# A change to a kernel

A Trainium2 kernel in raw Bass. Each change is traced through the code before it is run; then its result is given, and at the end why.

## The inputs

From the reference program:

~~~python
D_MODEL = 1024
BATCH = 1
SEQ = 1024
DEPTH = 1
GRID_W = 64
HEAD_DIM = 64
D_MIX = D_MODEL
A_HEADS = 8
A_KV_HEADS = 2
B_HEADS = 8
A_WIDTH = A_HEADS * HEAD_DIM
A_KV_WIDTH = A_KV_HEADS * HEAD_DIM
B_WIDTH = B_HEADS * HEAD_DIM
SPLITS = (A_WIDTH, A_KV_WIDTH, A_KV_WIDTH, A_WIDTH, B_WIDTH, B_WIDTH, B_WIDTH, B_WIDTH)
D_IN = sum(SPLITS)
Q_BLOCK = 128
AXIS_DIM = HEAD_DIM // 2
ROPE_PAIRS = AXIS_DIM // 2
ROPE_THETA = 10000.0
NA_KH = 8
NA_KW = 16
NA_COL_BLOCK = 16
NA_BAND = NA_COL_BLOCK + NA_KW
EPS = 1e-6
A_HEAD_DIM = 64
A_WIDTH_2 = A_HEADS * A_HEAD_DIM
DECAY_LORA = 64
ICLR_LORA = 64
DECAY_SCALE = 0.6065306597
GN_EPS = 64e-5
QK_NOPE_DIM = 64
QK_ROPE_DIM = 32
V_HEAD_DIM = 64
Q_LORA_RANK = 256
KV_LORA_RANK = 128
B_WIDTH_2 = B_HEADS * V_HEAD_DIM
NORM_EPS = 1e-6
N_BRANCHES = 2
SHIFT_COLS = 3 * A_WIDTH_2 + DECAY_LORA + ICLR_LORA
IN_COLS = SHIFT_COLS + A_WIDTH_2 + Q_LORA_RANK + KV_LORA_RANK + QK_ROPE_DIM + B_WIDTH_2 + N_BRANCHES * D_MODEL
def setup_inputs(seed=0):
    out = dict(first_inputs(seed))
    for name, value in second_inputs(seed + 1).items():
        if name != "x":
            out[name + "_2"] = value
    return out
def setup_inputs(seed=0):
    import zlib
    import numpy as np
    out = dict(_drawn_inputs(seed))
    spreads = {}
    factors = {'norm_gain': 8.0,
     'q_norm_a': 8.0,
     'k_norm_a': 8.0,
     'na_rpb': 8.0,
     'b_gate_2': 8.0,
     'k_k_2': 49.144,
     'gn_bias_2': 58.593,
     'g_q_2': 8.0,
     'g_kv_2': 7.947,
     'w0_2': 3.376,
     'w_decay_up_2': 6.012,
     'w_iclr_up_2': 2.888,
     'k_a_2': 8.0,
     'gn_gain_2': 8.0}
    for name, (base, spread) in spreads.items():
        noise = np.random.default_rng([zlib.crc32(name.encode()), seed]).standard_normal(out[name].shape)
        drawn = base * np.exp(spread * noise) if base else spread * noise
        out[name] = __import__('jax').numpy.asarray(drawn.astype(out[name].dtype))
    for name, factor in factors.items():
        out[name] = (out[name] * factor).astype(out[name].dtype)
    return out
~~~

## The kernel

This version passes the check below. Parts that the changes do not touch are left out, as marked.

~~~python
from contextlib import ExitStack
import numpy as np
import concourse.bass as bass
from concourse import mybir
F = mybir.dt.float32
R = mybir.dt.float32r
I32 = mybir.dt.int32
ALU = mybir.AluOpType
ACT = mybir.ActivationFunctionType
X = mybir.AxisListType.X
KB = 1024
T = 1024
# ... lines 13 to 17 left out
C_MD, C_MS, C_MI, C_MDT, C_MOT, C_I64, C_INV, C_ONE2 = 512, 576, 640, 704, 768, 832, 896, 912
# ... lines 19 to 29 left out
def constants():
# ... lines 31 to 34 left out
    same = (p[:, None] // 64) == (p[None, :] // 64)
# ... lines 36 to 41 left out
    c[:, C_MD:C_MD + 64] = (s < t) & blk
    c[:, C_MS:C_MS + 64] = s < t
    c[:, C_MI:C_MI + 64] = s <= t
    c[:, C_MDT:C_MDT + 64] = (t < s) & blk
    c[:, C_MOT:C_MOT + 64] = (t < s) & ~blk
# ... lines 47 to 54 left out
    ang = np.concatenate([ar, ar, ac, ac], 1).astype(np.float64)
    sign = np.where((np.arange(64) // 16) % 2 == 0, -1.0, 1.0)
    c[:, C_COS:C_COS + 512] = np.cos(ang).reshape(8, 128, 64).transpose(1, 0, 2).reshape(128, 512)
# ... lines 58 to 63 stand in the diff
        self.sem, self.engine, self.step, self.n, self.at = sem, engine, step, 0, {}
    def up(self, key):
        self.n += self.step
        self.mark(key)
        if self.engine is not None:
            self.engine.last = (self.sem, self.n)
        return self.step
# ... lines 71 to 73 left out
        self.at[key] = self.n
    def __getitem__(self, key):
        return self.sem, (self.at[key] if Event.tables_known else self.at.get(key, 0))
class Engine:
    def __init__(self):
        self.last, self.at = None, {}
    def end(self, phase):
        self.at[phase] = self.last
# ... lines 82 to 89 left out
class Waits:
    def __init__(self, engine):
        self.engine, self.seen = engine, {}
    def wait_ge(self, sem, value):
        if Event.tables_known and value and self.seen.get(id(sem), 0) < value:
            self.seen[id(sem)] = value
            self.engine.wait_ge(sem, value)
def bc(ap, dim, n):
    shape = list(ap.shape)
    shape.insert(dim, n)
    return ap.unsqueeze(dim).to_broadcast(shape)
def tile128(i):
    return slice(128 * i, 128 * i + 128)
def half512(half):
    return slice(512 * half, 512 * half + 512)
def build(nc, a, out):
    ctx = ExitStack()
    with ctx:
        EVENTS = []
        def event(name, engine=None, step=1):
# ... lines 110 to 118 left out
        PE, ACTE, DVE, POOL = Engine(), Engine(), Engine(), Engine()
        EVERY = (PE, ACTE, DVE, POOL)
        ps_all = ctx.enter_context(nc.psum_tensor("ps", [128, 4096], F))
        banks = [ps_all[:, 512 * i:512 * (i + 1)] for i in range(8)]
        ALL = tuple(range(8))
        HIGH = tuple(range(6))
        where = {}
        def psum(key):
            return banks[where.get(key, 0)]
        RA, RW, RC, RS, W0 = 0, 64 * KB, 104 * KB, 108 * KB, 114 * KB
        AH = sb([128, 8, T], R, RA)
        AL = sb([128, 8, T], R, RA + 32 * KB)
        WST = sb([128, 2048], F, RW)
        WHI = [sb([128, 2048], R, RW + (8 + 8 * i) * KB) for i in range(2)]
        WLO = [sb([128, 2048], R, RW + (24 + 8 * i) * KB) for i in range(2)]
# ... lines 134 to 184 left out
        TU, CU_, MP = 256, 4, 2
# ... lines 186 to 241 left out
        def mask(col, n):
            return bc(cst(col, 64), 1, n)
# ... lines 244 to 311 left out
        d_y = [landing(f"y{n}") for n in range(2)]
# ... lines 313 to 318 left out
        prep_mm, turn_tr, gram_mm, inv_mm, plan_mm, chain_mm, norm_mm, lat_tr = by(
# ... lines 320 to 322 left out
        qk_hi, v_out, g_out, dense_out, prep_a, inv_a, plan_a, norm_a, lat_a, merge_a = by(
# ... lines 324 to 326 left out
        qk_lo, mixed_v, resid_v, prep_v, gram_v, inv_v, plan_v, chain_v, norm2_v, lat_v, merge_v = by(
# ... lines 328 to 377 left out
        HEADS = ((512, 2), (0, 4), (256, 4))
# ... lines 379 to 412 left out
        STAGE_US, NAT_US, INV_US, CHAIN_US, NORM_US, LOAD_US, OFFSET = 0.94, 0.61, 0.57, 0.67, 0.54, 8, 18
# ... lines 414 to 490 left out
        def pe_program(e, w):
            held = [[] for _ in range(8)]
            rot = [0]
            def bank_at(key, b, *emptied):
                for ev, k in held[b]:
                    w.wait_ge(*ev[k])
                held[b] = list(emptied)
                where[key] = b
                return banks[b]
# ... lines 500 to 644 left out
            def band_scores(m):
# ... lines 646 to 650 left out
                for x, (q, k) in enumerate(((QH, KH), (QL, KH), (QH, KL))):
                    for s in range(2):
                        pr = slice(64 * s, 64 * s + 64)
# ... lines 654 to 732 left out
            def dense(il):
                for what, key, k in dense_walk(il, wt):
                    if what == "pause":
                        yield
                    elif what == "mm":
# ... lines 738 to 753 left out
                        if key[0] == "c":
                            i = 4 * key[2] + key[3]
                            dst = ps[:, 0:wplan[b][2]]
                            (lh, ll), (rh, rl) = (AH[:, k, tile128(i)], AL[:, k, tile128(i)]), (hi[:, k, :], lo[:, k, :])
                        else:
                            dst = ps
                            (lh, ll), (rh, rl) = ((hi[:, k, tile128(key[2])], lo[:, k, tile128(key[2])]),
                                                  (AH[:, k, half512(key[3])], AL[:, k, half512(key[3])]))
                        e.matmul(dst, lh, rh, start=k == 0, stop=False)
                        e.matmul(dst, lh, rl, start=False, stop=False)
                        m = e.matmul(dst, ll, rh, start=False, stop=k == 7)
                        if k == 7:
                            m.then_inc(dense_mm.sem, dense_mm.up(key))
            slot_turn = [0, 0]
            def unit(il, u):
# ... lines 769 to 771 left out
                AR, BK, BHN, KHN, VNN = S.AR, S.BK, S.BHN, S.KHN, S.VNN
                ARB, AKT, RKT = S.GM
                ND, NDT, NOT, B4, B6 = S.CH
                B3, B5 = S.NB[:, :, 0, :], S.NB[:, :, 1, :]
                ZA_, ZB_ = S.ZZ
                cols = slice(TU * h, TU * h + TU)
                def mine(key, *emptied):
                    slot_turn[n] += 1
                    return bank_at((u, key), 3 * n + slot_turn[n] % 3, *emptied)
                def head_sums(sq, ready, key):
                    ps = mine(key, (norm2_v, (u, key, "mean")))
                    w.wait_ge(*ready)
                    for m in range(MP):
                        i = e.matmul(ps[:, 2 * m:2 * m + 2], sq[:, tile128(m)], cst(C_ONE2, 2), start=True, stop=True)
                    i.then_inc(prep_mm.sem, prep_mm.up((u, key)))
                def head_spread(key, emptied):
                    w.wait_ge(*prep_p[u, key, "spread"])
                    ps = mine((key, "spread"), emptied)
                    for m in range(MP):
# ... lines 791 to 796 left out
                for p0, name in ((0, "decay"), (64, "rate")):
                    ps = mine(name, (prep_a, (u, name)))
# ... lines 799 to 801 left out
                    m = e.matmul(ps[:, 0:TU], LW[p0:p0 + 64, tile128(j)], WA[p0:p0 + 64, cols], start=True, stop=True)
# ... lines 803 to 812 left out
                def turn(name, src, *ready):
                    ps = mine(("turn", name), (prep_a, (u, "turn", name)))
                    for r in ready:
                        w.wait_ge(*r)
                    for m in range(MP):
                        s = AR[:, 0, 2 * m:2 * m + 2, :].rearrange("p c t -> p (c t)") if name == "a" else src[:, tile128(m)]
# ... lines 819 to 821 left out
                turn("v", S.FV[:, 1:TU + 1], prep_v[u, "v1"])
# ... lines 823 to 826 left out
                ps = mine("bonus", (prep_v, (u, "bonus")))
                w.wait_ge(*prep_v[u, "bo"])
                m = e.matmul(ps[:, 0:TU], cst(C_BLK, 128), TM[:, :], start=True, stop=True)
                m.then_inc(prep_mm.sem, prep_mm.up((u, "bonus")))
                if u + 2 < NU:
                    for s in range(3):
# ... lines 833 to 845 stand in the diff
                    if s == 0:
                        grams("t", 64, lambda pr, c: AR[pr, 0, c, :], lambda pr, c: BK[pr, c, 0, :], "not")
                    yield INV_US
                def blocks(key, lhs, rhs, *emptied):
                    ps = mine(key, *emptied)
                    for x in range(CU_):
                        for q in range(2):
                            pq = slice(64 * q, 64 * q + 64)
                            i = e.matmul(ps[pq, 64 * x:64 * x + 64], lhs(pq, x), rhs(pq, x), start=True, stop=True)
# ... lines 855 to 865 stand in the diff
                w.wait_ge(*inv_a[u, "n2"])
                w.wait_ge(*inv_v[u, "n2t"])
                blocks("n4", whole(B4), whole(B3), (inv_a, (u, "n4")))
                blocks("n4t", whole(B3), whole(B4), (inv_v, (u, "n4t")))
                yield INV_US
                w.wait_ge(*prep_p[u, "d1"])
# ... lines 872 to 875 left out
                blocks("n8t", whole(ND), whole(NDT), (inv_a, (u, "n8t")))
                yield INV_US
                w.wait_ge(*inv_v[u, "d2"])
                blocks("d3", whole(NDT), whole(B6), (inv_v, (u, "d3")))
# ... lines 880 to 884 left out
                def full(key, lhs, rhs):
                    ps = mine(key, (inv_v, (u, key)))
# ... lines 887 to 892 stand in the diff
                w.wait_ge(*prep_a[u, "turn", "a"])
                full("z", S.BD, ZA_)
# ... lines 895 to 900 left out
                W_ = lambda x, pq, m: ZA_[pq, MP * x + m, 0:64]
                U_ = lambda x, pq, m: ZA_[pq, MP * x + m, 64:128]
                H_ = lambda buf: (lambda x, pq, m: buf[pq, m, 64 * x:64 * x + 64])
# ... lines 904 to 910 stand in the diff
                        for pairs in (((0, 0), (1, 1)), ((0, 1), (1, 0))):
# ... lines 912 to 918 stand in the diff
                il.need("z", j)
                while il.units < u:
                    yield 0
                yb = bank_at((u, "yb"), 3 * n + 2, (chain_v, (u, "y")))
                for c in range(CU_):
                    cur = c % 2
                    if c:
                        w.wait_ge(*chain_v[u, c - 1])
                    elif h:
# ... lines 928 to 934 stand in the diff
                        m = e.matmul(sp[64:128, 0:64], S.MTS[64:128, c, :], S2[64:128, cur, :], start=True, stop=True)
                        m.then_inc(chain_mm.sem, chain_mm.up((u, "state", c)))
                    e.matmul(yb[0:64, 64 * c:64 * c + 64], S2[0:64, cur, :], S.QSS[0:64, c, :], start=True, stop=True)
                    m = e.matmul(yb[64:128, 64 * c:64 * c + 64], S2[64:128, cur, :], S.QSS[64:128, c, :], start=True, stop=True)
                    m.then_inc(chain_mm.sem, chain_mm.up((u, "y", c)))
# ... lines 940 to 942 left out
                ps = mine("center", (norm2_v, (u, "yc")))
                w.wait_ge(*chain_v[u, "y"])
                m = e.matmul(ps[:, 0:TU], cst(C_BLKM, 128), S.YT[:, :], start=True, stop=True)
# ... lines 946 to 1033 left out
            def latent_value(x):
                n0, n1, i, c = m_pair(x)
                pts = [m_place(n)[3] for n in (n0, n1)]
                ob = bank_at(("ot", M_Z + x), 7, (attn_v, ("latent", x)))
                if i > 3:
                    w.wait_ge(*prob_lo[M_Z + n1, 0])
                w.wait_ge(*prob_hi[M_Z + n1, int(i > 3)])
# ... lines 1041 to 1093 left out
        def act_program(e, w):
# ... lines 1095 to 1126 left out
            def rope_squares(i, n):
                c0, heads = HEADS[n]
# ... lines 1129 to 1133 left out
            for n in range(3):
                wt.enter()
                c0 = (512, 0, 256)[n]
# ... lines 1137 to 1251 left out
            def band_turned(m):
                for s in range(2):
                    w.wait_ge(*prob_tr[m, s])
                    e.activation(PBN[m % 3][s][:, :], psum(("t", m, s))[:, 0:384], ACT.Copy).then_inc(prob_hi.sem, prob_hi.up((m, s)))
            def band_value(m):
# ... lines 1257 to 1259 left out
                e.activation(GTT[m % 2][:, :], psum(("ot", m))[:, 128:256], ACT.Copy).then_inc(value_t.sem, value_t.up(m))
            def mixed_part(i):
                w.wait_ge(*attn_v[15, "out"])
                w.wait_ge(*dense_mm["q", 3, 1])
                e.activation(AH[:, 0:4, tile128(i)], QKV[:, i, 0:512].rearrange("p (k c) -> p k c", c=128), ACT.Copy).then_inc(tile_hi.sem, tile_hi.up(("m", i)))
            def band_part(p, r):
                w.wait_ge(*attn_v[B_Z + 8 * p + 4 * r + 3, "out"])
                w.wait_ge(*dense_mm["q", 3, 1])
                e.activation(by_band(AH[:, 4 + p, half512(r)]), banded(MIXT[:, p, half512(r)]), ACT.Copy).then_inc(tile_hi.sem, tile_hi.up(("b", p, r)))
# ... lines 1269 to 1272 left out
            for p in range(4):
                wt.enter()
                for x, (what, half) in enumerate(QK):
                    wt.tick(24)
                    w.wait_ge(*dense_mm[what, p, half])
                    if what == "q":
                        e.activation(banded(QH[:, half512(half)]), by_band(psum(("band", what, p, half))), ACT.Copy).then_inc(
                            qk_hi.sem, qk_hi.up((what, p, half)))
                    else:
                        e.activation(KH[:, half512(half)], psum(("band", what, p, half)), ACT.Copy, scale=0.125).then_inc(qk_hi.sem, qk_hi.up((what, p, half)))
# ... lines 1283 to 1336 left out
            def dense(il):
                for what, key, k in dense_walk(il, wt):
                    if what == "pause":
                        yield
                    elif what == "out":
                        if key == ("c", 1, 0, 2):
                            for t, dst in enumerate((SINT, COST)):
                                w.wait_ge(*lat_v["angle", t])
                                e.activation(dst[:, :, :], dst[:, :, :], ACT.Sin).then_inc(lat_a.sem, lat_a.up(("sin", t)))
# ... lines 1346 to 1356 left out
                        e.activation(o, i, ACT.Copy).then_inc(dense_out.sem, dense_out.up(key))
            def unit(il, u):
# ... lines 1359 to 1361 left out
                ND, NDT, NOT, B4, B6 = S.CH
                B3 = S.NB[:, :, 0, :]
                ZA_ = S.ZZ[0]
                before = u - 2
                if u < 2:
                    for s in range(3):
# ... lines 1368 to 1375 stand in the diff
                    w.wait_ge(*prep_mm[u, name])
                    e.activation(dst[:, :], psum((u, name))[:, 0:TU], ACT.Sigmoid, bias=vec(bias, j)).then_inc(prep_a.sem, prep_a.up((u, name)))
# ... lines 1378 to 1392 left out
                def turn(name):
                    w.wait_ge(*turn_tr[u, name])
                    pv = psum((u, ("turn", name)))[:, 0:TU].rearrange("p (m c) -> p m c", c=128)
                    if name == "a":
                        e.activation(ZA_[:, 0:MP, 0:64], pv[:, :, 0:64], ACT.Copy)
                        e.activation(ZA_[:, MP:2 * MP, 0:64], pv[:, :, 64:128], ACT.Copy).then_inc(prep_a.sem, prep_a.up((u, "turn", "a")))
                    else:
                        e.activation({"b": S.BHN, "k": S.KHN, "v": S.VNN}[name][:, :, :], pv, ACT.Copy).then_inc(prep_a.sem, prep_a.up((u, "turn", name)))
# ... lines 1401 to 1412 left out
                def blocks_out(key, dst):
                    w.wait_ge(*inv_mm[u, key])
                    pv = psum((u, key))[:, 0:64 * CU_].rearrange("p (x c) -> p x c", x=CU_)
                    e.activation(dst, pv, ACT.Copy).then_inc(inv_a.sem, inv_a.up((u, key)))
# ... lines 1417 to 1422 left out
                w.wait_ge(*prep_p[u, "d1"])
                w.wait_ge(*inv_mm[u, "n4t"])
                blocks_out("n4", ND[:, :, :])
# ... lines 1426 to 1433 left out
                pv = psum((u, "f"))[:, 0:64 * CU_].rearrange("p (x c) -> p x c", x=CU_)
                for q in range(2):
                    pq = slice(64 * q, 64 * q + 64)
                    e.activation(S.BF[pq, :, 64 * q:64 * q + 64], pv[pq], ACT.Copy).then_inc(inv_a.sem, inv_a.up((u, "f", q)))
                yield INV_US
                for it in range(3):
                    yield INV_US
# ... lines 1441 to 1450 stand in the diff
                e.activation(S.ZAT[:, :], S.ZAT[:, :], ACT.Silu).then_inc(plan_a.sem, plan_a.up((u, "za")))
                while il.units < u:
# ... lines 1453 to 1460 left out
                e.activation(E1[:, :], S.YT[:, :], ACT.Square).then_inc(norm_a.sem, norm_a.up((u, "yc2")))
# ... lines 1462 to 1464 left out
            def late():
                for _ in range(LANDED):
                    yield
                for x in range(4):
                    w.wait_ge(*d_cn[x // 2]["all"])
                    two = slice(2 * x, 2 * x + 2)
# ... lines 1471 to 1486 left out
            for h in range(4):
                w.wait_ge(*prep_v["wa shift", h])
                e.activation(WA[0:64, TU * h:TU * h + TU], slots[h % 2].FR[0:64, 1:TU + 1], ACT.Tanh).then_inc(prep_a.sem, prep_a.up(("wa", h)))
# ... lines 1490 to 1500 left out
            def keys(j, half):
                w.wait_ge(*dense_mm["km", j, half])
                w.wait_ge(*lat_v["km", j, half])
                e.activation(KTM[0:64, 2 * j + 1, half512(half)], psum(("km", j, half))[64:128, :], ACT.Copy).then_inc(lat_a.sem, lat_a.up(("km", j, half)))
            for j, half in KEYS_FIRST:
                keys(j, half)
            def turn_queries(i):
                w.wait_ge(*lat_tr["qt", i, 1])
                e.activation(QTM[:, 4:8, tile128(i)], psum(("qt", i, 1))[0:96, :].rearrange("p (h c) -> p h c", c=128), ACT.Copy).then_inc(
                    lat_a.sem, lat_a.up(("qt", i, 1)))
            wt.enter()
            for i in range(NT):
                for g in range(2):
# ... lines 1514 to 1516 left out
                    e.activation(QN[i % 2][:, 384 * g:384 * g + 384], psum(("qn", i, g))[:, 0:384], ACT.Copy, scale=96.0 ** -0.5).then_inc(
# ... lines 1518 to 1528 left out
            def latent_products(tiles):
                for i in tiles:
                    w.wait_ge(*dense_mm["vn", i])
                    e.activation(VN[:, i, :], psum(("vn", i)), ACT.Copy, scale=0.5).then_inc(lat_a.sem, lat_a.up(("vn", i)))
            def split_outputs(k, half):
                w.wait_ge(*attn_v["latent", 8 * k + 7 - half])
                e.activation(YBH[:, k, half512(half)], ZT[:, k, half512(half)], ACT.Copy).then_inc(lat_a.sem, lat_a.up(("yb", k, half)))
            def spread_sums(x):
# ... lines 1537 to 1540 left out
                e.activation(RSB[x % 2].rearrange("p (s c) -> p s c", s=2), bc(RIN[:, c:c + 3:2], 2, 64), ACT.Copy).then_inc(lat_a.sem, lat_a.up(("sums", x)))
            for n in range(64 + 5):
                if m_valued(n + 1) is not None:
                    spread_sums(m_valued(n + 1))
                if 2 <= n < 66:
# ... lines 1546 to 1551 left out
                    e.activation(pt[:, 512 * half:wd], psum(("t", z, half))[:, 0:wd - 512 * half], ACT.Copy).then_inc(prob_hi.sem, prob_hi.up((z, half)))
# ... lines 1553 to 1606 left out
        def dve_program(e, w):
# ... lines 1608 to 1642 left out
            def rope(i, n):
                c0, heads = HEADS[n]
# ... lines 1645 to 1659 left out
            def rope_end(i, n):
                c0, heads = HEADS[n]
# ... lines 1662 to 1664 left out
                e.tensor_tensor(QKV[:, i, c0:c0 + wd], ROT[z][:, 0, 0:wd], ROT[z][:, 1, 0:wd], ALU.add).then_inc(rope_v.sem, rope_v.up(("done", i, n)))
# ... lines 1666 to 1736 left out
                e.reciprocal(RIN[:, c:c + 4], RSM[:, c:c + 4]).then_inc(attn_v.sem, attn_v.up((q, "sums")))
# ... lines 1738 to 1871 left out
            def residual(n, width, i):
                xs = XR[:, i, 256 * n:256 * n + width]
                w.wait_ge(*dense_mm["wo1", n + width // 256 - 1, i])
                w.wait_ge(*d_x[i]["residual"])
                e.tensor_tensor(xs, xs, psum(("wo1", n, i))[:, 0:width], ALU.add).then_inc(resid_v.sem, resid_v.up((n, i)))
# ... lines 1877 to 1916 left out
            e.tensor_tensor(ang, bc(VT[:, 0:8], 2, 16), bc(cst(C_INV, 16), 1, 8), ALU.mult).then_inc(*latent("ang"))
            for t, (dst, turn_, add) in enumerate(((SINT[:, :, :], 0.0, 0.0), (COST[:, :, :], 0.25, float(np.pi / 2)))):
# ... lines 1919 to 1925 left out
                e.scalar_tensor_tensor(out=f2(dst), in0=f2(yy), scalar=-c1, in1=f2(ang), op0=ALU.mult, op1=ALU.add).then_inc(*latent(("c1", t)))
                w.wait_ge(*lat_v["c1", t])
                e.scalar_tensor_tensor(out=f2(dst), in0=f2(yy), scalar=-c2, in1=f2(dst), op0=ALU.mult, op1=ALU.add).then_inc(*latent(("c2", t)))
                w.wait_ge(*lat_v["c2", t])
                e.scalar_tensor_tensor(out=f2(dst), in0=f2(yy), scalar=-c3, in1=f2(dst), op0=ALU.mult, op1=ALU.add).then_inc(*latent(("c3", t)))
                w.wait_ge(*lat_v["c3", t])
                e.tensor_scalar(dst, dst, add, None, ALU.add).then_inc(*latent(("added", t)))
                w.wait_ge(*lat_v["added", t])
                e.tensor_scalar(dst, dst, 3.1415925, -3.1415925, ALU.min, ALU.max).then_inc(*latent(("angle", t)))
            RA_, RB_ = RT[:, 0], RT[:, 1]
            def rotate(x4, cos, sin, key):
                w.wait_ge(*DVE.last)
                e.tensor_tensor(RA_, x4, bc(cos, 2, 2), ALU.mult).then_inc(*latent((key, "cos")))
# ... lines 1939 to 1941 left out
                e.tensor_tensor(x4[:, :, 0, :], RA_[:, :, 0, :], RB_[:, :, 0, :], ALU.subtract).then_inc(*latent((key, "first")))
# ... lines 1943 to 1949 left out
            def shifted(buf, tmp, mu, key):
                x = buf[:, 1:TU + 1]
                e.tensor_tensor(tmp[:, :], buf[:, 0:TU], x, ALU.subtract).then_inc(prep_v.sem, prep_v.up((key, "difference")))
# ... lines 1953 to 1958 left out
            def unit(il, u):
# ... lines 1960 to 1962 left out
                AR, BK, BON, YT, ZAT, DG, PCT = S.AR, S.BK, S.BON, S.YT, S.ZAT, S.DG, S.PCT
                ARB, AKT, RKT = S.GM
                ND, NDT, NOT, B4, B6 = S.CH
# ... lines 1966 to 1968 left out
                r_, k_, v_ = (b_[:, 1:TU + 1] for b_ in (S.FR, S.FK, S.FV))
# ... lines 1970 to 1975 left out
                def head_mean(key, c0, mul, add, floor):
                    w.wait_ge(*prep_mm[u, key])
                    if floor is None:
                        i = e.tensor_scalar(STAT[:, c0:c0 + CU_], psum((u, key))[:, 0:CU_], mul, add, ALU.mult, ALU.add)
                    else:
                        i = e.tensor_scalar(STAT[:, c0:c0 + CU_], psum((u, key))[:, 0:CU_], floor, None, ALU.max)
                    i.then_inc(norm2_v.sem, norm2_v.up((u, key, "mean")))
                before = u - 2
                if u < 2:
                    for s in range(3):
# ... lines 1986 to 1993 stand in the diff
                loaded(1)
                shifted(S.FK, TM, vec("mu", 4 + j), (u, "k1"))
# ... lines 1996 to 2000 left out
                e.tensor_tensor_scan(CU[:, :], RST[:, 0:TU], SG[:, :], 0.0, ALU.mult, ALU.add).then_inc(*did("cu"))
# ... lines 2002 to 2016 left out
                e.tensor_tensor(KK[:, :], KK[:, :], psum((u, ("kk", "spread")))[:, 0:TU], ALU.mult).then_inc(*did("kn"))
# ... lines 2018 to 2020 left out
                e.scalar_tensor_tensor(out=AR[:, 0], in0=ch3(KK[:, :]), scalar=-1.0, in1=ch3(E2[:, :]), op0=ALU.mult, op1=ALU.mult).then_inc(*did("a0"))
# ... lines 2022 to 2030 left out
                e.tensor_tensor(BK[:, :, 1, :], ch3(k_), ch3(E3[:, :]), ALU.mult).then_inc(*did("b1"))
                w.wait_ge(*prep_v[u, "b"])
                e.tensor_tensor(BK[:, :, 0, :], ch3(TM[:, :]), ch3(E3[:, :]), ALU.mult).then_inc(*did("b0"))
# ... lines 2034 to 2036 left out
                e.tensor_tensor(ch3(CU[:, :]), BK[:, :, 0, :], bc(PCT[:, :], 2, 64), ALU.mult).then_inc(*did("bh"))
                e.tensor_tensor(ch3(SG[:, :]), BK[:, :, 1, :], bc(PCT[:, :], 2, 64), ALU.mult).then_inc(*did("kh"))
# ... lines 2039 to 2041 left out
                e.tensor_tensor(BON[:, :], v_, psum((u, "bonus"))[:, 0:TU], ALU.mult).then_inc(*did("bonus"))
                if u + 2 < NU:
                    for s in range(3):
                        il.need("f", 4 * s + (u + 2) // 4)
                yield NAT_US
# ... lines 2047 to 2067 stand in the diff
                def wide(key):
                    w.wait_ge(*inv_mm[u, key])
                    return psum((u, key))[:, 0:128 * CU_].rearrange("p (x c) -> p x c", x=CU_)
# ... lines 2071 to 2073 left out
                e.tensor_copy(NDT[:, :, :], block("n4t")).then_inc(inv_v.sem, inv_v.up((u, "n4t")))
                yield INV_US
                w.wait_ge(*prep_p[u, "d1"])
# ... lines 2077 to 2084 left out
                pv = block("d4")
                for q in range(2):
                    pq = slice(64 * q, 64 * q + 64)
                    e.tensor_tensor(BD[pq, :, 64 * q:64 * q + 64], pv[pq], B5[pq], ALU.add).then_inc(inv_v.sem, inv_v.up((u, "d4", q)))
# ... lines 2089 to 2092 left out
                    w.wait_ge(*inv_v[u, "z"])
                    e.tensor_tensor(ZA_[:, :, :], wide(f"z{it}"), ZB_[:, :, :], ALU.add).then_inc(inv_v.sem, inv_v.up((u, f"z{it}")))
                    yield INV_US
# ... lines 2096 to 2109 stand in the diff
                    yield 0
# ... lines 2111 to 2117 stand in the diff
                            w.wait_ge(*chain_mm[u - 1, "y", CU_ - 1])
                        e.tensor_tensor(S2[:, (c + 1) % 2, :], psum((u, "sp", c))[:, 0:64], S.GS[:, c, :], ALU.add).then_inc(
# ... lines 2120 to 2132 stand in the diff
                w.wait_ge(*chain_v[u, "y"])
                e.tensor_tensor(YT[:, :], YT[:, :], psum((u, "center"))[:, 0:TU], ALU.subtract).then_inc(*normal("yc"))
                yield NORM_US
# ... lines 2136 to 2140 left out
                e.tensor_tensor(YT[:, :], YT[:, :], psum((u, ("gn", "spread")))[:, 0:TU], ALU.mult).then_inc(*normal("scaled"))
                w.wait_ge(*norm2_v[u, "scaled"])
                e.tensor_scalar(YT[:, :], YT[:, :], vec("gn_gain", j), vec("gn_bias", j), ALU.mult, ALU.add).then_inc(*normal("gained"))
                w.wait_ge(*norm2_v[u, "gained"])
                e.tensor_tensor(YT[:, :], YT[:, :], BON[:, :], ALU.add).then_inc(*normal("bonus"))
                yield NORM_US
                w.wait_ge(*plan_a[u, "za"])
                w.wait_ge(*norm2_v[u, "bonus"])
                e.tensor_tensor(YT[:, :], YT[:, :], ZAT[:, :], ALU.mult).then_inc(*normal("gated"))
                yield NORM_US
            def late():
# ... lines 2152 to 2163 left out
                for s, width in ((0, 256), (1, 128)):
                    e.tensor_scalar(s_ms[:, s, :], s_in[:, s, :], 1.0 / width, 1e-6, ALU.mult, ALU.add).then_inc(*latent(("ms", s)))
# ... lines 2166 to 2184 left out
            for h in range(4):
# ... lines 2186 to 2193 left out
                e.tensor_copy(WA[64:128, TU * h:TU * h + TU], S.FR[64:128, 1:TU + 1]).then_inc(prep_v.sem, prep_v.up(("wa", h)))
# ... lines 2195 to 2237 left out
            def latent_sums(x):
                n0, n1, _, _ = m_pair(x)
                c = (M_Z + n0) % 16
                w.wait_ge(*prob[M_Z + n1])
# ... lines 2242 to 2273 left out
            e.tensor_tensor(YBL[:, 3, half512(0)], ZT[:, 3, half512(0)], YBH[:, 3, half512(0)].bitcast(F), ALU.subtract).then_inc(*latent(("yb", 3, 0)))
# ... lines 2275 to 2339 left out
        def pool_program(e, w):
# ... lines 2341 to 2361 left out
            def rope(i, n):
                c0, heads = HEADS[n]
# ... lines 2364 to 2369 left out
            def turn_table(what, m):
                g = GT[:, 64:128] if what == "k" else GT[:, 0:64]
                w.wait_ge(*(d_kg["all"] if what == "k" else gain_v["q"]))
                if m == 0:
                    w.wait_ge(*d_cos["all"])
                    e.tensor_tensor(TURNS[what][0][:, :, :], COS[:, :, :], bc(g, 1, 8), ALU.mult).then_inc(rope_p.sem, rope_p.up(("cos", what)))
                else:
                    w.wait_ge(*d_sin["all"])
                    for f in range(2):
                        for x in range(2):
                            o = slice(32 * x + 16 * f, 32 * x + 16 * f + 16)
                            s = 32 * x + 16 * (1 - f)
                            e.tensor_tensor(TURNS[what][1][:, :, o], SIN[:, :, o], bc(g[:, s:s + 16], 1, 8), ALU.mult).then_inc(
# ... lines 2383 to 2465 left out
            def first_columns(n, u):
                if u % 4 == 0:
                    unit_inputs_free(w, n, u)
                    for b_ in (slots[n].FR, slots[n].FK):
                        e.memset(b_[:, 0:1], 0.0)
                    e.memset(slots[n].FV[:, 0:1], 0.0).then_inc(zero_p.sem, zero_p.up((u, "previous")))
            def unit(il, u):
# ... lines 2473 to 2475 left out
                ND = S.CH[0]
                r_ = S.FR[:, 1:TU + 1]
                before = u - 2
                def did(name):
                    return prep_p.sem, prep_p.up((u, name))
                def spread(key, c0, spread_before):
                    w.wait_ge(*norm2_v[u, key, "mean"])
                    power(STAT[:, c0 + 8:c0 + 8 + CU_], STAT[:, c0:c0 + CU_], CU_, (u, key))
# ... lines 2484 to 2486 left out
                    e.tensor_copy(S.HX[:, :, :], bc(STAT[:, c0 + 8:c0 + 8 + CU_], 2, 64)).then_inc(prep_p.sem, prep_p.up((u, key, "spread")))
                if u < 2:
                    for s in range(3):
                        il.need("f", 4 * s + j)
# ... lines 2491 to 2498 stand in the diff
                spread("kk", 256 + 64 * n, (before, "gn", "spread") if before >= 0 else None)
                yield STAGE_US
                w.wait_ge(*prep_a[u, "e1"])
                w.wait_ge(*prep_v[u, "r1"])
                e.tensor_tensor(S.AR[:, 1], ch3(r_), ch3(E1[:, :]), ALU.mult).then_inc(*did("a1"))
# ... lines 2504 to 2507 left out
                e.tensor_tensor(S.DG[:, :, :], mask(C_I64, CU_), bc(S.PCT[:, :], 2, 64), ALU.mult).then_inc(*did("dg"))
# ... lines 2509 to 2513 left out
                        il.need("f", 4 * s + (u + 2) // 4)
                    first_columns(n, u + 2)
# ... lines 2516 to 2522 stand in the diff
                for _ in range(8):
                    yield INV_US
# ... lines 2525 to 2531 left out
                if h == 0:
                    if u:
                        w.wait_ge(*chain_v[u - 1, CU_ - 2])
                        w.wait_ge(*chain_mm[u - 1, "y", CU_ - 1])
# ... lines 2536 to 2580 left out
            for k in range(4):
                for half in (1, 0) if k < 3 else (1,):
                    w.wait_ge(*lat_a["yb", k, half])
                    e.tensor_tensor(YBL[:, k, half512(half)], ZT[:, k, half512(half)], YBH[:, k, half512(half)].bitcast(F), ALU.subtract).then_inc(
                        lat_p.sem, lat_p.up(("yb", k, half)))
# ... lines 2586 to 2601 left out
        def sp_program(e, w):
            def fetch(b):
                src, kt, width = wplan[b]
# ... lines 2605 to 2623 left out
            def tile_load(dst, src, i, key):
                e.dma_start(dst, src).then_inc(d_x[i].sem, d_x[i].up(key))
# ... lines 2626 to 2948 left out
~~~

## The check

Each version is built for the chip and then run in the instruction-level simulator with its race detector on. The run must end, and the outputs must be finite and agree with the reference within bounds. A version can fail by a data race, a semaphore race, a deadlock, NaN or inf, wrong values, a read of memory that it has not written, or a refusal by the build. The simulator fills memory that was never written with NaN and refuses most reads of bytes that still belong to an earlier tile.

## Change 1, to the kernel above

~~~diff
--- before.py
+++ after.py
@@ -58,6 +58,8 @@
     c[:, C_SIN:C_SIN + 512] = (np.sin(ang) * sign).reshape(8, 128, 64).transpose(1, 0, 2).reshape(128, 512)
     c[:, C_RST:C_RST + 1024] = (np.arange(T) % 64 != 0)[None]
     return c.astype(np.float32)
+def tile64(i):
+    return slice(64 * i, 64 * i + 64)
 class Event:
     tables_known = False
     def __init__(self, sem, engine=None, step=1):
@@ -833,13 +835,14 @@
                         il.need("f", 4 * s + (u + 2) // 4)
                 yield NAT_US
                 def grams(key, width, left, right, done):
-                    ps = [mine((key, x), (gram_v, (u, done, x))) for x in range(2)]
+                    ps = mine(key, (gram_v, (u, done)))
                     w.wait_ge(*prep_p[u, "a1"])
                     w.wait_ge(*prep_v[u, "b0"])
                     for m in range(MP):
                         for x, q in ((0, 0), (1, 1), (0, 1), (1, 0)):
                             pr = slice(64 * x, 64 * x + 64)
-                            i = e.matmul(ps[x][64 * q:64 * q + 64, width * m:width * m + width], left(pr, 2 * m + q), right(pr, 2 * m + q), start=True, stop=True)
+                            c0 = width * (MP * x + m)
+                            i = e.matmul(ps[64 * q:64 * q + 64, c0:c0 + width], left(pr, 2 * m + q), right(pr, 2 * m + q), start=True, stop=True)
                     i.then_inc(gram_mm.sem, gram_mm.up((u, key)))
                 for s, done in ((0, "arb"), (1, "rkt")):
                     grams(s, 128, lambda pr, c: BK[pr, c, s, :], lambda pr, c: AR[pr, :, c, :], done)
@@ -855,11 +858,11 @@
                     i.then_inc(inv_mm.sem, inv_mm.up((u, key)))
                 def whole(buf):
                     return lambda pq, x: buf[pq, x]
-                w.wait_ge(*gram_v[u, "not", 1])
+                w.wait_ge(*gram_v[u, "ndt"])
                 blocks("n2", whole(NDT), whole(ND), (inv_a, (u, "n2")))
                 blocks("n2t", whole(ND), whole(NDT), (inv_v, (u, "n2t")))
                 yield INV_US
-                w.wait_ge(*gram_v[u, "rkt", 1])
+                w.wait_ge(*gram_v[u, "rkt"])
                 w.wait_ge(*prep_a[u, "turn", "v"])
                 blocks("x", whole(AKT), lambda pq, x: VNN[pq, x % MP, 64 * (x // MP):64 * (x // MP) + 64], (inv_a, (u, "x")))
                 yield INV_US
@@ -887,6 +890,7 @@
                     for x in range(CU_):
                         i = e.matmul(ps[:, tile128(x)], lhs[:, x, :], rhs[:, x, :], start=True, stop=True)
                     i.then_inc(inv_mm.sem, inv_mm.up((u, key)))
+                w.wait_ge(*gram_v[u, "not"])
                 w.wait_ge(*inv_v[u, "d4", 1])
                 blocks("f", whole(NOT), lambda pq, x: S.BD[pq, x, pq], (inv_a, (u, "f", 1)))
                 w.wait_ge(*inv_a[u, "x"])
@@ -904,7 +908,7 @@
                 G_ = lambda buf: (lambda x, pq, m: buf[pq, MP * x + m, :])
                 for name, terms, emptier in (("mt", [(W_, H_(BHN))], plan_v), ("g", [(H_(BHN), U_), (H_(KHN), H_(VNN))], plan_a),
                                              ("q", [(W_, G_(ARB))], plan_v), ("y", [(U_, G_(ARB)), (H_(VNN), G_(RKT))], plan_a)):
-                    ps = [mine((name, q), (emptier, (u, name, q))) for q in range(2)]
+                    ps = mine(name, (emptier, (u, name)))
                     w.wait_ge(*inv_v[u, "z2"])
                     w.wait_ge(*prep_a[u, "turn", "k"])
                     for m in range(MP):
@@ -912,7 +916,7 @@
                             for y, (l, r) in enumerate(terms):
                                 for x, q in pairs:
                                     pq = slice(64 * q, 64 * q + 64)
-                                    i = e.matmul(ps[q][64 * x:64 * x + 64, 64 * m:64 * m + 64], l(x, pq, m), r(x, pq, m),
+                                    i = e.matmul(ps[64 * x:64 * x + 64, tile64(2 * m + q)], l(x, pq, m), r(x, pq, m),
                                                  start=y == 0, stop=y == len(terms) - 1)
                     i.then_inc(plan_mm.sem, plan_mm.up((u, name)))
                     yield INV_US
@@ -928,7 +932,7 @@
                         w.wait_ge(*chain_v[u - 1, CU_ - 1])
                     else:
                         w.wait_ge(*prep_p[u, "state"])
-                    w.wait_ge(*plan_v[u, "q", 1])
+                    w.wait_ge(*plan_v[u, "q"])
                     if not (h == 3 and c == CU_ - 1):
                         sp = bank_at((u, "sp", c), 3 * n + c % 2, (chain_v, (u, c)))
                         e.matmul(sp[0:64, 0:64], S.MTS[0:64, c, :], S2[0:64, cur, :], start=True, stop=True)
@@ -1368,8 +1372,8 @@
                         il.need("f", 4 * s + j)
                 if before >= 0:
                     w.wait_ge(*norm2_v[before, "gated"])
-                    w.wait_ge(*plan_a[before, "y", 1])
-                    w.wait_ge(*plan_v[before, "q", 1])
+                    w.wait_ge(*plan_a[before, "y"])
+                    w.wait_ge(*plan_v[before, "q"])
                     w.wait_ge(*chain_mm[before, "y", CU_ - 1])
                 w.wait_ge(*vec_v["vec"])
                 for name, dst, bias in (("decay", SG, "w0"), ("rate", AI, "a0")):
@@ -1441,10 +1445,8 @@
                 for name, dst in (("mt", None), ("g", S.GS), ("q", None), ("y", S.YL)):
                     if dst is not None:
                         w.wait_ge(*plan_mm[u, name])
-                        for q in range(2):
-                            pv = psum((u, (name, q)))[:, 0:64 * MP].rearrange("p (m c) -> p m c", c=64)
-                            o = dst[:, :, :].rearrange("p (m q) c -> p m q c", q=2)[:, :, q, :]
-                            e.activation(o, pv, ACT.Copy).then_inc(plan_a.sem, plan_a.up((u, name, q)))
+                        pv = psum((u, name))[:, 0:TU].rearrange("p (x c) -> p x c", c=64)
+                        e.activation(dst[:, :, :], pv, ACT.Copy).then_inc(plan_a.sem, plan_a.up((u, name)))
                     yield INV_US
                 il.need("z", j)
                 w.wait_ge(*d_za[n][u])
@@ -1986,8 +1988,8 @@
                         il.need("f", 4 * s + j)
                 if before >= 0:
                     w.wait_ge(*norm2_v[before, "gated"])
-                    w.wait_ge(*plan_a[before, "y", 1])
-                    w.wait_ge(*plan_v[before, "q", 1])
+                    w.wait_ge(*plan_a[before, "y"])
+                    w.wait_ge(*plan_v[before, "q"])
                     w.wait_ge(*chain_mm[before, "y", CU_ - 1])
                 else:
                     w.wait_ge(*prep_v["wa", 3])
@@ -2047,21 +2049,18 @@
                 w.wait_ge(*prep_v[u, "bonus"])
                 w.wait_ge(*prep_p[u, "dg"])
                 w.wait_ge(*prep_a[u, "turn", "k"])
-                for s, d0, d1, n0, n1, k0 in ((0, ND, ARB, "nd", "arb", C_MD), (1, AKT, RKT, "akt", "rkt", C_MS)):
-                    w.wait_ge(*gram_mm[u, s])
-                    for x in range(2):
-                        gs = slice(MP * x, MP * x + MP)
-                        pv = psum((u, (s, x)))[:, 0:TU].rearrange("p (m s c) -> p m s c", s=2, c=64)
-                        e.tensor_tensor(d0[:, gs, :], pv[:, :, 0, :], mask(k0, MP), ALU.mult).then_inc(gram_v.sem, gram_v.up((u, n0, x)))
-                        e.tensor_tensor(d1[:, gs, :], pv[:, :, 1, :], mask(C_MI, MP), ALU.mult).then_inc(gram_v.sem, gram_v.up((u, n1, x)))
-                    if s == 0:
-                        w.wait_ge(*gram_mm[u, "t"])
-                        for x in range(2):
-                            gs = slice(MP * x, MP * x + MP)
-                            pv = psum((u, ("t", x)))[:, 0:64 * MP].rearrange("p (m c) -> p m c", c=64)
-                            e.tensor_tensor(NDT[:, gs, :], pv, mask(C_MDT, MP), ALU.mult).then_inc(gram_v.sem, gram_v.up((u, "ndt", x)))
-                            e.tensor_tensor(NOT[:, gs, :], pv, mask(C_MOT, MP), ALU.mult).then_inc(gram_v.sem, gram_v.up((u, "not", x)))
-                    yield INV_US
+                def gram(key, s, width, dst, k, name):
+                    w.wait_ge(*gram_mm[u, key])
+                    pv = psum((u, key))[:, 0:width * CU_].rearrange("p (x s c) -> p x s c", x=CU_, c=64)
+                    e.tensor_tensor(dst[:, :, :], pv[:, :, s, :], mask(k, CU_), ALU.mult).then_inc(gram_v.sem, gram_v.up((u, name)))
+                gram(0, 0, 128, ND, C_MD, "nd")
+                gram("t", 0, 64, NDT, C_MDT, "ndt")
+                gram(0, 1, 128, ARB, C_MI, "arb")
+                gram("t", 0, 64, NOT, C_MOT, "not")
+                yield INV_US
+                gram(1, 0, 128, AKT, C_MS, "akt")
+                gram(1, 1, 128, RKT, C_MI, "rkt")
+                yield INV_US
                 def block(key):
                     w.wait_ge(*inv_mm[u, key])
                     return psum((u, key))[:, 0:64 * CU_].rearrange("p (x c) -> p x c", x=CU_)
@@ -2096,14 +2095,9 @@
                 for name in ("mt", "g", "q", "y"):
                     if name in ("mt", "q"):
                         w.wait_ge(*plan_mm[u, name])
-                        for q in range(2):
-                            pv = psum((u, (name, q)))[:, 0:64 * MP].rearrange("p (m c) -> p m c", c=64)
-                            view = lambda b_: b_[:, :, :].rearrange("p (m q) c -> p m q c", q=2)[:, :, q, :]
-                            if name == "mt":
-                                e.tensor_tensor(view(S.MTS), pv, view(DG), ALU.add).then_inc(plan_v.sem, plan_v.up((u, name, q)))
-                            else:
-                                e.tensor_tensor(view(S.QSS), pv, AR[:, 1].rearrange("p (m q) c -> p m q c", q=2)[:, :, q, :], ALU.add).then_inc(
-                                    plan_v.sem, plan_v.up((u, name, q)))
+                        pv = psum((u, name))[:, 0:TU].rearrange("p (x c) -> p x c", c=64)
+                        dst, other = (S.MTS, DG[:, :, :]) if name == "mt" else (S.QSS, AR[:, 1])
+                        e.tensor_tensor(dst[:, :, :], pv, other, ALU.add).then_inc(plan_v.sem, plan_v.up((u, name)))
                     yield INV_US
                 il.need("z", j)
                 while il.units < u:
@@ -2111,7 +2105,7 @@
                 for c in range(CU_):
                     if not (h == 3 and c == CU_ - 1):
                         w.wait_ge(*chain_mm[u, "state", c])
-                        w.wait_ge(*plan_a[u, "g", 1])
+                        w.wait_ge(*plan_a[u, "g"])
                         if c:
                             w.wait_ge(*chain_mm[u, "y", c - 1])
                         elif u:
@@ -2120,13 +2114,13 @@
                             chain_v.sem, chain_v.up((u, c)))
                     if c == CU_ - 1:
                         il.units += 1
+                        w.wait_ge(*chain_mm[u, "y", CU_ - 1])
+                        w.wait_ge(*plan_a[u, "y"])
+                        if before >= 0:
+                            w.wait_ge(*d_y[n][before])
+                        e.tensor_tensor(YT[:, :], psum((u, "yb"))[:, 0:TU], S.YL[:, :, :].rearrange("p c t -> p (c t)"), ALU.add).then_inc(
+                            chain_v.sem, chain_v.up((u, "y")))
                     yield CHAIN_US
-                w.wait_ge(*chain_mm[u, "y", CU_ - 1])
-                w.wait_ge(*plan_a[u, "y", 1])
-                if before >= 0:
-                    w.wait_ge(*d_y[n][before])
-                e.tensor_tensor(YT[:, :], psum((u, "yb"))[:, 0:TU], S.YL[:, :, :].rearrange("p c t -> p (c t)"), ALU.add).then_inc(
-                    chain_v.sem, chain_v.up((u, "y")))
                 def normal(key):
                     return norm2_v.sem, norm2_v.up((u, key))
                 w.wait_ge(*norm_mm[u, "center"])
@@ -2491,8 +2485,8 @@
                     first_columns(n, u)
                 if before >= 0:
                     w.wait_ge(*norm2_v[before, "gated"])
-                    w.wait_ge(*plan_a[before, "y", 1])
-                    w.wait_ge(*plan_v[before, "q", 1])
+                    w.wait_ge(*plan_a[before, "y"])
+                    w.wait_ge(*plan_v[before, "q"])
                     w.wait_ge(*chain_mm[before, "y", CU_ - 1])
                 yield STAGE_US
                 yield STAGE_US
@@ -2516,7 +2510,7 @@
                 yield NAT_US
                 yield INV_US
                 yield INV_US
-                w.wait_ge(*gram_v[u, "nd", 1])
+                w.wait_ge(*gram_v[u, "nd"])
                 w.wait_ge(*prep_v[u, "bonus"])
                 w.wait_ge(*prep_a[u, "turn", "k"])
                 e.tensor_tensor(S.NB[:, :, 1, :], ND[:, :, :], mask(C_I64, CU_), ALU.add).then_inc(*did("d1"))
~~~

### Trace

1. Hunks in order.
- H1: new helper `tile64(i)`, a slice of 64.
- H2: PE `grams`: one PSUM bank per key instead of two; column `c0 = width * (MP * x + m)`; release key `(u, done)`.
- H3: PE wait before "n2" becomes `gram_v[u, "ndt"]`; before "x" `gram_v[u, "rkt"]`.
- H4: new PE wait `gram_v[u, "not"]` before `blocks("f", ...)`.
- H5, H6: PE plan products: one bank per name; output `ps[64x:64x+64, tile64(2m+q)]`.
- H7, H8, H10, H14, H15: waits renamed to keys without the index.
- H9: ACT empties "g" and "y" with one copy of 256 columns.
- H11: DVE `gram` helper: six instructions, order nd, ndt, arb, not, akt, rkt.
- H12: DVE empties "mt" and "q" with one add each.
- H13: DVE "g" wait renamed; the YT add moves before the last `yield CHAIN_US`.

2. H2, the matmuls of `grams`. `left(pr, 2m+q)` and `right(pr, 2m+q)` read SBUF partitions `pr = 64x:64x+64`, so x is the row tile. The output partitions `64q:64q+64` make q the column tile. Key 0, width 128, MP = 2, m = 0:
- (x0,q0): rows 0-63, output partitions 0-63, columns 0:128.
- (x1,q1): rows 64-127, output partitions 64-127, columns 256:384.
- (x0,q1): rows 0-63, output partitions 64-127, columns 0:128.
- (x1,q0): rows 64-127, output partitions 0-63, columns 256:384.

For m = 1 the columns are 128:256 and 384:512. The largest column is 512, which is one bank.

Before the change `ps[x]` gave each row tile its own bank. Now matmul 2 (row tile 64) and matmul 3 (row tile 0) write the same bank on partitions 64-127 back to back, with no wait between them. Matmuls 1 and 4 share partitions 0-63 from different row tiles.

Does queue order close this? Matmuls start and end in program order, but those in different row groups run concurrently. The Trainium skill, "PSUM — Partial Sum Buffer", states that different row tiles cannot access one bank at the same time, that software must synchronise them, and that two such writes into one bank and quadrant raised the collision error when measured. Disjoint columns do not help, since the guard is by bank and quadrant. The waits `prep_p[u, "a1"]` and `prep_v[u, "b0"]` stand before the loop, with none inside it, and the only increment is on the last matmul. This is a PSUM bank conflict, first in unit u = 0, key 0, on every schedule.

3. Does `blocks` weaken step 2? There `ps[pq, ...]`, `lhs(pq, x)` and `rhs(pq, x)` use the same `pq`: row tile 0 writes only partitions 0-63, row tile 64 only 64-127. No quadrant receives two row tiles, so this pattern differs from the new `grams`, and step 2 stands.

4. H5, H6, plan products. Here `pq` follows q (row tile) and the output partitions follow x. For "mt", m = 0:
- (x0,q0): partitions 0-63, columns 0:64.
- (x1,q1): partitions 64-127, columns 64:128.
- (x0,q1): partitions 0-63, columns 64:128.
- (x1,q0): partitions 64-127, columns 0:64.

Matmuls 1 and 3 write partitions 0-63 of one bank from row tiles 0 and 64, two instructions apart and without a wait. The old `ps[q]` kept them in separate banks. This is the conflict of step 2 again, later in the unit.

5. Accumulation bits for "g" and "y" (two terms). For pairs ((0,0),(1,1)): y = 0 issues `start` on partitions 0-63 and then on 64-127; y = 1 adds to both. The second `start` clears bits only in its own quadrants, so the first group stays open. The next pair set starts after both groups have ended, and `start` clears bits, not data. In issue order the sums would be right.

6. Layouts. `gram` views `0:width*4` as `(x s c)` with block index `MP*x + m`, which equals the old `gs` placement `d0[:, MP*x + m]`. For width 128, s has size 2; for width 64, size 1, and `s = 0` is used. `mask(k, 4)` has shape [128, 4, 64], as `dst`. For the plans, block `2m+q` equals the old view `(m q)` with q = 2. `DG[:, :, :]` and `AR[:, 1]` are indexed the same way. Each DVE instruction has one PSUM tensor input. Every column read, 0:512 or 0:256, is written on both partition halves. The index maps agree.

7. Bank rotation in `mine`: `3n + slot_turn % 3`. `grams` now takes three turns: key 0 in bank a, "t" in a+1, key 1 in a+2. Then "n2" takes a and waits for `(u, "arb")`; "n2t" takes a+1 and waits for `(u, "not")`; "x" takes a+2 and waits for `(u, "rkt")`. In DVE order "arb" is the last reader of key 0, "not" of "t", "rkt" of key 1, so each release key is the last read of its bank. DVE needs only `gram_mm` for these, which PE raises before those waits, so no cycle forms. The four plan names take four turns; "y" reuses the bank of "mt" after `plan_v (u, "mt")`. `bank_at` for "yb" and "sp" waits on whatever `held[b]` holds, so the shifted rotation is covered.

8. Waits changed in H3 and H4. "n2" and "n2t" read NDT and ND: `gram_v` counts nd = 1, ndt = 2 within the unit, so the "ndt" wait covers both. "x" reads AKT: "rkt" (6) follows "akt" (5). NOT is read by "f" after the new wait on "not" (4). ARB and RKT are read in the plans, after PE has waited for "rkt". Pool reads ND after "nd", now one instruction for all four blocks. No removed wait leaves a printed reader uncovered. Whether a left-out line still names an old key such as `(u, "q", 1)` cannot be seen; it would raise an error at build.

9. H13. The YT add keeps its three waits and only moves ahead of one yield. It waits for `chain_mm[u, "y", 3]`, which PE raises after `chain_v[u, 2]`, already issued by DVE on trip c = 2. The interleaver that orders the two units at yields is left out, so its effect on other units' order is not traced. `chain_v` values come from the tables in DVE issue order and stay consistent.

10. Weighing. Layouts, accumulation flags, bank releases and renamed waits close in steps 5 to 8. The fault that remains is certain on every schedule: matmuls of different row tiles write one PSUM bank and quadrant with nothing but queue order between them, first in `grams` key 0 of unit 0, then in "t", key 1 and the plan products. A deadlock from H13 or a stale key is only possible and rests on unseen lines. A pass would need the simulator to treat PE issue order as sufficient here. The forecast is a PSUM bank conflict reported as a data race.

Verdict before the run: it fails with a data race (chance of passing: 17 in 100).

### Result

The version failed with a data race.

~~~text
PsumBankConflict: PSUM bank conflict (core 0): PE WRITE(ps) and the earlier PE WRITE(ps) both use PSUM bank 1, partitions 64-95, and nothing orders them: the earlier instruction is PE instruction #5455 and engine PE is only synchronized with PE instructions through #5444. PSUM collision: two Tensor Engine matmuls from different row tiles (stationary operands at SBUF partitions 64 and 0, tiling mode 64x64) write the same PSUM bank quadrant (partitions 64-127 and 64-127) without ordering. The PE array runs different row tiles of one tiling mode concurrently; on trn2 this is NRT error 1004 (PSUM_COLLISION) at 4 or more fp32 columns per matmul and silently wrong sums at 1-2 columns.
Prior Instruction I-15988 :  PE Matmult out=[dt.float32@ps_set+262912:[[4096, 64], [1, 128]]] in=[dt.float32@t102_150_set+32832:[[512, 64], [256, 2], [1, 64]], dt.float32@t103_151_set+32896:[[512, 64], [1, 64]]] start_tensor_calc=True stop_tensor_calc=True tile_size=(64, 64) tile_position=(64, 64) 
Current Instruction I-15989 :  PE Matmult out=[dt.float32@ps_set+262656:[[4096, 64], [1, 128]]] in=[dt.float32@t102_150_set+64:[[512, 64], [256, 2], [1, 64]], dt.float32@t103_151_set+128:[[512, 64], [1, 64]]] start_tensor_calc=True stop_tensor_calc=True tile_size=(64, 64) tile_position=(0, 64) 
~~~

## Trying a fix

Step 2 found this fault. The message's PE #5455 (I-15989, tile position (0, 64)) and the earlier I-15988 (tile position (64, 64)) are its matmuls 3 and 2 at m = 0, in bank 1. Step 4's plan products need the same cure.

~~~diff
--- before.py
+++ after.py
@@ -839,10 +839,13 @@
                     w.wait_ge(*prep_p[u, "a1"])
                     w.wait_ge(*prep_v[u, "b0"])
-                    for m in range(MP):
-                        for x, q in ((0, 0), (1, 1), (0, 1), (1, 0)):
-                            pr = slice(64 * x, 64 * x + 64)
-                            c0 = width * (MP * x + m)
-                            i = e.matmul(ps[64 * q:64 * q + 64, c0:c0 + width], left(pr, 2 * m + q), right(pr, 2 * m + q), start=True, stop=True)
-                    i.then_inc(gram_mm.sem, gram_mm.up((u, key)))
+                    for part, pairs in (((u, key, "same"), ((0, 0), (1, 1))), ((u, key), ((0, 1), (1, 0)))):
+                        for m in range(MP):
+                            for x, q in pairs:
+                                pr = slice(64 * x, 64 * x + 64)
+                                c0 = width * (MP * x + m)
+                                i = e.matmul(ps[64 * q:64 * q + 64, c0:c0 + width], left(pr, 2 * m + q), right(pr, 2 * m + q), start=True, stop=True)
+                        i.then_inc(gram_mm.sem, gram_mm.up(part))
+                        if len(part) == 3:
+                            w.wait_ge(*gram_mm[part])
                 for s, done in ((0, "arb"), (1, "rkt")):
                     grams(s, 128, lambda pr, c: BK[pr, c, s, :], lambda pr, c: AR[pr, :, c, :], done)
@@ -912,6 +915,6 @@
                     w.wait_ge(*inv_v[u, "z2"])
                     w.wait_ge(*prep_a[u, "turn", "k"])
-                    for m in range(MP):
-                        for pairs in (((0, 0), (1, 1)), ((0, 1), (1, 0))):
+                    for part, pairs in (((u, name, "same"), ((0, 0), (1, 1))), ((u, name), ((0, 1), (1, 0)))):
+                        for m in range(MP):
                             for y, (l, r) in enumerate(terms):
                                 for x, q in pairs:
@@ -919,5 +922,7 @@
                                     i = e.matmul(ps[64 * x:64 * x + 64, tile64(2 * m + q)], l(x, pq, m), r(x, pq, m),
                                                  start=y == 0, stop=y == len(terms) - 1)
-                    i.then_inc(plan_mm.sem, plan_mm.up((u, name)))
+                        i.then_inc(plan_mm.sem, plan_mm.up(part))
+                        if len(part) == 3:
+                            w.wait_ge(*plan_mm[part])
                     yield INV_US
                 il.need("z", j)
~~~

Each half now gives every quadrant one row tile, and PE waits for the last matmul of the first half before the tiles swap. One bank per key stays. `gram_mm` rises by 6 a unit and `plan_mm` by 8, with the final keys still on the last matmuls. Each accumulation group ends before the next starts in its quadrants. Left-out readers and the moved YT add remain small risks. Chance of passing: 85 in 100.

The patched version passed the check.

The patched version passed, so the simulator found no unordered row-tile writes and no deadlock from the moved YT add; it was not run on a chip. The patch cures the fault: the added wait covers the first half's writes. It gives up overlap between the two halves of each product and keeps one bank per key. The plan-product edit was not tested alone. The try pairs the numbers wrongly: in the message, PE instruction #5455 is the earlier one, I-15988 (matmul 2), and I-15989 (matmul 3) is the current one. No other printed place needs mending.

## Why change 1 failed

The message gives the rule, and the Trainium skill, "PSUM — Partial Sum Buffer", agrees: matmuls from different row tiles of one tiling mode must not write one bank quadrant without ordering. The original kernel used the same loop order and was protected by `ps[x]`, and in the plan products by `ps[q]`, one bank per row tile.

A chip would be harmed (not run): these matmuls write 128 fp32 columns, and both sources give error 1004 at 4 or more.

The trace in hindsight. Step 2 decided it. Its "u = 0" is not confirmed by the message.

Step 1 miscounts the hunks: the diff has 16. Its H13 joins two of them, the "g" wait and the moved YT add, so the two Pool renames are the 15th and 16th.

Step 7 says "DVE needs only `gram_mm` for these", which is false: DVE first waits on three more events, `prep_v[u, "bonus"]`, `prep_p[u, "dg"]` and `prep_a[u, "turn", "k"]`.

Step 4's conflict was not reached in the failing run, and the patched version orders those writes with a wait. Steps 8 and 9 rested partly on left-out lines. The patched version keeps the renamed waits, the moved YT add and the change's bank rotation. It built, so no stale event key was looked up, and it ended without deadlock in the simulator.

To carry over. When a change merges PSUM banks under row-tiled matmuls, list each matmul's stationary operand start partition and its output partitions. Two row tiles of one tiling mode writing one bank quadrant need a wait or an explicit drain between them, since disjoint columns and queue order do not protect them.
